# A change to a kernel

A Trainium2 kernel in raw Bass. Each change is traced through the code before it is run; then its result is given, and at the end why.

## The inputs

From the reference program:

~~~python
D_MODEL = 1024
BATCH = 1
SEQ = 1024
DEPTH = 1
GRID_W = 64
MEM_TOKENS = 256
MLSTM_HEADS = 4
MLSTM_QK_DIM = 64
MLSTM_V_DIM = 128
MLSTM_CHUNK = 64
MLSTM_CONV = 5
NA_HEADS = 8
NA_HEAD_DIM = 32
NA_WIN_ROWS = 8
NA_WIN_COLS = 16
MEM_HEADS = 4
MEM_HEAD_DIM = 64
N_BRANCH = 3
D_FF = 4 * D_MODEL
EPS = 1e-6
MLSTM_QK_W = MLSTM_HEADS * MLSTM_QK_DIM
MLSTM_V_W = MLSTM_HEADS * MLSTM_V_DIM
NA_W = NA_HEADS * NA_HEAD_DIM
MEM_W = MEM_HEADS * MEM_HEAD_DIM
IN_SPLITS = (2 * MLSTM_QK_W, MLSTM_V_W, MLSTM_V_W, 2 * MLSTM_HEADS, 2 * MLSTM_HEADS,
             3 * NA_W, MEM_W, N_BRANCH * D_MODEL)
D_IN = sum(IN_SPLITS)
A_DK = 128
A_DV = 128
A_HEADS = D_MODEL // (2 * A_DV)
CONV_K = 4
B_DK = 128
B_DV = 128
B_HEADS = D_MODEL // (2 * B_DV)
ROPE_BASE = 10000.0
CHUNK = 64
N_GROUPS = 8
EXPERTS_PER_GROUP = 8
N_EXPERTS = N_GROUPS * EXPERTS_PER_GROUP
TOP_K = 2
D_EXPERT = 256
A_QK = A_HEADS * A_DK
A_V = A_HEADS * A_DV
A_CONV = 2 * A_QK + A_V
B_QK = B_HEADS * B_DK
def setup_inputs(seed=0):
    out = dict(first_inputs(seed))
    for name, value in second_inputs(seed + 1).items():
        if name != "x":
            out[name + "_2"] = value
    return out
def setup_inputs(seed=0):
    import zlib
    import numpy as np
    out = dict(_drawn_inputs(seed))
    spreads = {}
    factors = {'conv_b': 4.02,
     'b_igate': 8.0,
     'g_na_q': 4.163,
     'g_na_k': 4.412,
     'rpb': 4.382,
     'g_mem': 4.277,
     'g_mem_q': 4.787,
     'g_mem_k': 6.107,
     'attn_norm_2': 3.197,
     'norm_a_2': 6.521,
     'norm_b_2': 8.0,
     'ffn_norm_2': 4.17,
     'final_norm_2': 2.868}
    for name, (base, spread) in spreads.items():
        noise = np.random.default_rng([zlib.crc32(name.encode()), seed]).standard_normal(out[name].shape)
        drawn = base * np.exp(spread * noise) if base else spread * noise
        out[name] = jnp.asarray(drawn.astype(out[name].dtype))
    for name, factor in factors.items():
        out[name] = (out[name] * factor).astype(out[name].dtype)
    return out
~~~

## The kernel

This version passes the check below. Parts that the changes do not touch are left out, as marked.

~~~python
import itertools
import math
from contextlib import ExitStack
import numpy as np
import concourse.bass as bass
from concourse import mybir
ALU = mybir.AluOpType
ACT = mybir.ActivationFunctionType
AX = mybir.AxisListType
F32 = mybir.dt.float32
I32 = mybir.dt.int32
U32 = mybir.dt.uint32
F32R = mybir.dt.float32r
P = 128
BANK = 512
D = 1024
S = 1024
KT = D // P
TT = S // P
# ... lines 20 to 22 left out
M_HEADS, M_QK, M_V, M_CONV = 4, 64, 128, 5
NA_HEADS, NA_HD, GRID_W, WIN_R, WIN_C = 8, 32, 64, 8, 16
MEM_HEADS, MEM_HD = 4, 64
A_HEADS, A_CONV_K = 4, 4
# ... lines 27 to 30 left out
class Steps:
    def __init__(self, nc, ctx, name):
        self.sem = ctx.enter_context(nc.semaphore(name))
        self.count = 0
    def done(self, ins):
        ins.then_inc(self.sem, 1)
        self.count += 1
        return ins
    def settle(self, eng):
        eng.wait_ge(self.sem, self.count)
    def then_wait(self, eng, ins):
        self.done(ins)
        self.settle(eng)
class Chip:
    def __init__(self, nc, ctx, io):
        self.nc, self.io, self.ctx = nc, io, ctx
        self.psum = ctx.enter_context(nc.psum_tensor("banks", [P, 8, BANK], F32))
        self.raw = ctx.enter_context(nc.sbuf_tensor("raw_weights", [P, KT, HALF], F32))
# ... lines 49 to 57 left out
    def bank(self, i, n=BANK, parts=P):
        return self.psum[0:parts, i, 0:n]
    def sb(self, mem, name, shape, dt=F32):
        return mem.enter_context(self.nc.sbuf_tensor(name, shape, dt))
# ... lines 62 to 66 left out
    def sem(self, mem, name):
        return mem.enter_context(self.nc.semaphore(name))
# ... lines 69 to 77 left out
    def parts(self, j):
        return [self.split_ring[:, j % RING, i, :, :] for i in range(2)]
    def wide_parts(self, j):
        return [wide(p) for p in self.parts(j)]
    def split_chunk(self, dve, j):
        if j >= len(self.chunks):
            return
        upper, lower = self.parts(j)
        dve.wait_ge(self.raw_landed, 16 * (j + 1))
        if j >= RING:
            dve.wait_ge(self.used, j - RING + 1)
        take_upper(self.nc.vector, upper, self.raw[:, :, :]).then_inc(self.upper_done, 1)
        dve.wait_ge(self.upper_done, j + 1)
        take_lower(self.nc.vector, lower, self.raw[:, :, :], upper).then_inc(self.split_done, 1)
    def wait_split(self, pe, j):
        pe.wait_ge(self.split_done, j + 1)
# ... lines 94 to 107 left out
C_FFN = C_OUT + 4
C_IN2 = C_FFN + 32
# ... lines 110 to 153 left out
def first_norm(c, name, tiles, n_split, hT, needed, others, w_if):
    nc, n, upper = c.nc, len(tiles), hT[0]
    XS, XN, NB, SOON = 3, 2, 4, 4
    with ExitStack() as mem:
# ... lines 158 to 163 left out
        ss = c.sb(mem, name + "_ss", [P, n])
# ... lines 165 to 171 left out
        copied = c.sem(mem, name + "_copied")
# ... lines 173 to 175 left out
        V = Steps(nc, mem, name + "_dve_steps")
# ... lines 177 to 281 left out
class TileNorm:
# ... lines 283 to 285 left out
        self.ss, self.ms, self.rstd = (c.sb(mem, name + n, [P, TT]) for n in ("_ss", "_ms", "_rstd"))
# ... lines 287 to 295 left out
        self.copied = c.sem(mem, name + "_copied")
# ... lines 297 to 314 left out
    def scale(self, dve, i, x):
# ... lines 316 to 319 left out
    def turn(self, pe, i):
        pe.wait_ge(self.normed, i + 1)
        for g in range(2):
            b = 2 * i + g
            if b >= 4:
                pe.wait_ge(self.copied, b - 3)
            for k in range(4):
                last = self.c.nc.tensor.transpose(self.c.bank(b % 4)[:, k * P:(k + 1) * P],
                                                  self.row(i)[:, (4 * g + k) * P:(4 * g + k + 1) * P], self.c.k["ident"][:, :])
            last.then_inc(self.transposed, 1)
# ... lines 330 to 345 left out
        last = pe.matmul(out, acts[:, k, m * P:(m + 1) * P], w[:, k, :], start=(k == 0), stop=(k == kt - 1))
# ... lines 347 to 349 left out
        last = pe.matmul(out, w[:, k, c0:c0 + P], acts[:, k, t0:t0 + nt], start=(k == 0), stop=(k == kt - 1))
    return last
PASSES = ((0, 0), (0, 1), (1, 0))
def split_tokens(pe, bank, acts, pair, w, kt=KT):
    for a in range(2):
        m = 2 * pair + a
        for k in range(kt):
            for x, y in PASSES:
                last = pe.matmul(bank[:, a * HALF:(a + 1) * HALF], acts[x][:, k, m * P:(m + 1) * P].bitcast(F32R),
                                 w[y][:, k, :].bitcast(F32R), start=(k == 0 and x == y), stop=(k == kt - 1 and x == 1))
    return last
# ... lines 361 to 373 left out
def mlstm_inputs(c, hT, w_if, whole, qk_raw, qkT, v_sb, og, row, dec_row, m_dram, w_dram, stored):
    nc = c.nc
    PAD = M_CONV // 2
    with ExitStack() as mem:
        whole_back = c.sem(mem, "in1_whole_back")
        product = c.sem(mem, "in1_product")
        copied = c.sem(mem, "in1_copied")
# ... lines 381 to 392 left out
        I, X, T1, DCUM, A, M, W, WS = range(8)
        QK = [(2 * half + a, th) for half in range(2) for th in range(2) for a in range(2)]
# ... lines 395 to 399 left out
        def _(pe):
# ... lines 401 to 403 left out
            for i in range(EARLY_QK, 8):
                ch, th = QK[i]
# ... lines 406 to 423 left out
        def _(act):
            for i in range(24):
# ... lines 426 to 451 left out
                if i < 8:
                    ch, th = QK[i]
# ... lines 454 to 460 left out
        def _(dve):
# ... lines 462 to 501 left out
            for ch in range(4):
                if ch == 2:
                    c.split_chunk(dve, C_O)
                for i in range(M_CONV):
# ... lines 506 to 508 left out
                    else:
                        ins = nc.vector.scalar_tensor_tensor(qkT[:, ch, :], src, c.k["conv1"][:, ch, i:i + 1],
# ... lines 511 to 523 left out
def mlstm(c, qk_raw, qkT, v_sb, og, row, work, dec_row, m_dram, w_dram, stored, m_ring):
# ... lines 525 to 529 left out
    with ExitStack() as mem:
# ... lines 531 to 543 left out
        ss, ms, rstd = (part(TT, M_HEADS) for _ in range(3))
# ... lines 545 to 576 left out
        I, X, T1, DCUM, A, M, W, WS = range(8)
# ... lines 578 to 634 left out
                        last = nc.tensor.transpose(c.bank(6 + p % 2)[:, (2 * a + i) * P:(2 * a + i + 1) * P], qkT[:, 2 + i, chunk(j)], c.k["ident"][:, :])
# ... lines 636 to 640 left out
                    last = nc.tensor.transpose(c.bank(m - DONE)[:, h * P:(h + 1) * P], h_of(t, h), c.k["ident"][:, :])
# ... lines 642 to 644 left out
                    nc.tensor.transpose(c.bank(4)[:, which * 64 + m * 8:which * 64 + m * 8 + 8], row(r)[:, chunk(m)], c.k["ident"][0:8, 0:8])
# ... lines 646 to 691 left out
        def _(act):
            act.wait_ge(cols_ready, 2)
            def exps(n):
# ... lines 695 to 698 left out
                for h in range(M_HEADS):
                    last = nc.scalar.activation(weights[:, n % 4, place(h), :], m_ring[:, n % 4, h * P:(h + 1) * P], ACT.Exp,
                                                bias=a_col[:, j, 4 * d + h:4 * d + h + 1], scale=-1.0)
# ... lines 702 to 758 left out
        def _(dve):
# ... lines 760 to 809 left out
            def gate(m):
# ... lines 811 to 834 left out
def attention_inputs(c, whole, hT, memT, naT, v_na, qmT, kmT, v_mem):
# ... lines 836 to 842 left out
    NB, NR, NS, G = 6, 4, 3, 512 // NA_HD
    with ExitStack() as mem:
        raw = c.sb(mem, "at_raw", [P, NR, BANK])
        sq = c.sb(mem, "at_squares", [P, NS, BANK])
        ss = c.sb(mem, "at_ss", [P, n, G])
# ... lines 848 to 851 left out
        V = Steps(nc, mem, "at_dve_steps")
# ... lines 853 to 856 left out
        product = c.sem(mem, "at_product")
# ... lines 858 to 869 left out
        def _(pe):
            def turn(i):
                w = units[i][2]
                pe.wait_ge(normed, i + 1)
                if i >= 2:
                    pe.wait_ge(turned_copied, i - 1)
                for k in range(w // P):
                    last = nc.tensor.transpose(c.bank(NB + i % 2)[:, k * P:(k + 1) * P],
                                               raw[:, i % NR, k * P:(k + 1) * P], c.k["ident"][:, :])
                last.then_inc(turned, 1)
# ... lines 880 to 937 left out
        def _(dve):
# ... lines 939 to 956 left out
            for i, (j, m, w, hd, *_) in enumerate(units):
# ... lines 958 to 966 left out
                for lo, hi, q in ((0, 256, j != C_MEMKV), (256, 512, False)):
                    if lo < w:
                        v = raw[:, i % NR, lo:hi].rearrange("p (g d) -> p g d", d=hd)
                        r = rstd[:, i, lo // hd:hi // hd].unsqueeze(2).to_broadcast([P, 256 // hd, hd])
                        ins = nc.vector.scalar_tensor_tensor(v, v, hd ** -0.5 if q else 1.0, r, ALU.mult, ALU.mult)
# ... lines 972 to 982 left out
def attention(c, naT, v_na, qmT, kmT, v_mem, hnT, hcT, tables):
# ... lines 984 to 989 left out
    NS, NP, NT, MK = 3, 6, 2, MEM // P
# ... lines 991 to 996 left out
    with ExitStack() as mem:
# ... lines 998 to 1013 left out
        copied = c.sem(mem, "at_p_copied")
# ... lines 1015 to 1034 left out
        def _(pe):
# ... lines 1036 to 1054 left out
            def turn(u):
                pe.wait_ge(normed, u + 1)
                for i in range(banks_before[u], banks_before[u + 1]):
                    if i >= NT:
                        pe.wait_ge(copied, i - NT + 1)
                    for k in range(4):
                        if units[u][0] == "mem":
                            p = sc[:, u % NS, k // MK, k % MK * P:(k % MK + 1) * P]
                        else:
                            p = sc[:, u % NS, i - banks_before[u], k * P:(k + 1) * P]
                        last = nc.tensor.transpose(c.bank(4 + i % NT)[:, k * P:(k + 1) * P], p, c.k["ident"][:, :])
                    last.then_inc(turned, 1)
# ... lines 1067 to 1174 left out
def gated_branches(c, hT, branches, lowers, yT):
# ... lines 1176 to 1178 left out
    NB = 4
    with ExitStack() as mem:
# ... lines 1181 to 1186 left out
        gate = c.sb(mem, "br_gate", [P, 3, BANK])
# ... lines 1188 to 1283 left out
def project_norm(c, name, acts, j0, x_sb, residual, gain, whole=None, hT=None, keep=None, logits=None):
    nc = c.nc
    LAG = 3
    with ExitStack() as mem:
# ... lines 1288 to 1290 left out
        product = c.sem(mem, name + "_product")
        added = c.sem(mem, name + "_added")
        x_there = c.sem(mem, name + "_x_there")
        V = Steps(nc, mem, name + "_dve_steps")
# ... lines 1295 to 1427 left out
def ffn(c, hT, x_sb, uT, scratch, gain, x_rows):
    nc = c.nc
    LAG = 3
    with ExitStack() as mem:
        r = c.sb(mem, "ff_relu", [P, 2, BANK])
        norm = TileNorm(c, mem, "ff", scratch[:, 0:TileNorm.SLOTS, :], scratch[:, TileNorm.SLOTS, :])
        product = c.sem(mem, "ff_product")
# ... lines 1435 to 1438 left out
        V = Steps(nc, mem, "ff_dve_steps")
# ... lines 1440 to 1453 left out
        def _(pe):
            for f in range(QUARTERS):
                for i in range(16):
# ... lines 1457 to 1463 left out
                    split_channels(nc.tensor, c.bank(i % 8), hT, (i % 2) * BANK, BANK, c.parts(j), (i // 2 % 2) * P).then_inc(product, 1)
                for n in range(2):
                    for h in range(2):
# ... lines 1467 to 1470 left out
                        for m in range(TT):
# ... lines 1472 to 1476 left out
                            if h:
                                last.then_inc(product, 1)
# ... lines 1479 to 1485 left out
            for i in range(TT - LAG, TT):
                norm.turn(pe, i)
        @block.scalar
        def _(act):
            for f in range(QUARTERS):
                for i in range(16):
                    u = 16 * f + i
                    act.wait_ge(product, 32 * f + i + 1)
# ... lines 1494 to 1508 left out
        def _(dve):
            for f in range(QUARTERS):
                for i in range(16):
# ... lines 1512 to 1515 left out
                    if i == 0 and f:
                        dve.wait_ge(product, 32 * f)
                    V.then_wait(dve, nc.vector.tensor_tensor(square, square, square, ALU.mult))
                    split(dve, nc.vector, V, square, upper, lower).then_inc(squared, 1)
                    if i % 4 == 1:
                        c.split_chunk(dve, C_FFN + 8 * f + i // 4 + 1)
                for n in range(2):
                    last_pass = f == QUARTERS - 1 and n == 1
                    c.split_chunk(dve, C_FFN + 8 * f + 5 + 2 * n)
                    if last_pass:
                        c.split_chunk(dve, C_IN2)
                    for m in range(TT + LAG + 1 if last_pass else TT):
                        u = 16 * f + 8 * n + m
                        if m < TT:
                            dve.wait_ge(product, 32 * f + 16 + 8 * n + m + 1)
# ... lines 1531 to 1535 left out
                            nc.vector.tensor_tensor(x, x, c.bank(m), ALU.add).then_inc(added, 1)
                        if last_pass:
                            if m >= LAG + 1:
                                norm.lowers(dve, m - LAG - 1, hT[0], hT[1])
                            if 1 <= m <= TT:
# ... lines 1541 to 1547 stand in the diff
    with ExitStack() as mem:
        raw = c.sb(mem, "di_raw", [P, 2, PAD + S])
        cv = [conv[:, 2 * i:2 * i + 2, :] for i in range(2)]
        zeroed = c.sem(mem, "di_zeroed")
        wba_split = c.sem(mem, "di_beta_alpha_weights_split")
        w_ba = [c.sb(mem, "di_w_ba_" + n, [P, KT, 8])[:, :, :] for n in ("upper", "lower")]
        small_T = c.sb(mem, "di_beta_alpha_rows", [8, S])
        product = c.sem(mem, "di_product")
        copied = c.sem(mem, "di_copied")
        tap = Steps(nc, mem, "di_taps")
        conv_done = c.sem(mem, "di_conv_done")
        silu_done = c.sem(mem, "di_silu_done")
        turned = c.sem(mem, "di_turned")
# ... lines 1561 to 1568 stand in the diff
            c.load_chunks(sp, C_IN2 + 9)
        @block.tensor
        def _(pe):
            def turn(ch):
                pe.wait_ge(silu_done, ch + 1)
                for g in range(2):
                    b = 2 * ch + g
                    if b >= 4:
                        pe.wait_ge(turned_copied, b - 3)
                    for k in range(4):
                        last = nc.tensor.transpose(c.bank(NB + b % 4)[:, k * P:(k + 1) * P],
                                                   cv[ch % 2][:, g, k * P:(k + 1) * P], c.k["ident"][:, :])
                    last.then_inc(turned, 1)
            g = 0
            for ch in range(NCH):
                if ch % 2 == 0:
                    c.wait_split(pe, C_IN2 + ch // 2)
                for th in range(2):
                    if g >= NB:
                        pe.wait_ge(copied, g - NB + 1)
                    split_channels(nc.tensor, c.bank(g % NB), hT, th * BANK, BANK, c.parts(C_IN2 + ch // 2), ch % 2 * P).then_inc(product, 1)
# ... lines 1590 to 1603 stand in the diff
                for k in range(KT):
                    for x, y in PASSES:
                        last = nc.tensor.matmul(c.bank(g % NB, parts=8), w_ba[x][:, k, :].bitcast(F32R),
                                                hT[y][:, k, th * BANK:(th + 1) * BANK].bitcast(F32R),
# ... lines 1608 to 1617 stand in the diff
            def squares(ch):
                for g in range(2):
                    b = 2 * ch + g
                    act.wait_ge(turned_copied, b + 1)
                    for k in range(4):
                        if 4 * b + k:
                            act.wait_ge(squared, 4 * b + k)
                        nc.scalar.activation(junk[:, :], qkv[:, 4 * g + k, ch * P:(ch + 1) * P], ACT.Square,
                                             accum_out=ss[:, 4 * g + k, ch:ch + 1]).then_inc(squared, 1)
# ... lines 1627 to 1629 left out
            for ch in range(NCH):
                for th in range(2):
                    g = 2 * ch + th
                    act.wait_ge(product, g + 1)
                    if g % 4 == 3:
                        act.sem_inc(c.used, 1)
                    if ch >= 2 and th == 0:
                        act.wait_ge(conv_done, ch - 1)
                    nc.scalar.activation(raw[:, ch % 2, PAD + th * BANK:PAD + (th + 1) * BANK], c.bank(g % NB), ACT.Copy).then_inc(copied, 1)
                    if ch and th == 0:
                        silu(ch - 1)
# ... lines 1641 to 1660 stand in the diff
            def copy(ch):
                for g in range(2):
                    b = 2 * ch + g
                    dve.wait_ge(turned, b + 1)
                    nc.vector.tensor_copy(qkv[:, 4 * g:4 * g + 4, ch * P:(ch + 1) * P],
                                          c.bank(NB + b % 4).rearrange("p (a b) -> p a b", a=4)).then_inc(turned_copied, 1)
            for ch in range(NCH):
                if ch % 2 == 0:
                    c.split_chunk(dve, C_IN2 + ch // 2 + 1)
                if ch == 0:
                    wait_consts(c, dve)
                    split(dve, nc.vector, tap, c.k["w_ba"][:, :, :], w_ba[0], w_ba[1]).then_inc(wba_split, 1)
                dve.wait_ge(copied, 2 * ch + 2)
# ... lines 1674 to 1676 left out
                for i in range(A_CONV_K):
# ... lines 1678 to 1681 left out
                    else:
                        ins = nc.vector.scalar_tensor_tensor(dst, src, w, dst, ALU.mult, ALU.add)
                    if i < A_CONV_K - 1:
                        tap.then_wait(dve, ins)
                ins.then_inc(conv_done, 1)
                if ch:
                    copy(ch - 1)
            copy(NCH - 1)
# ... lines 1690 to 1696 stand in the diff
    return ap.rearrange("p (h d) -> p h d", d=G_DIM)
def per_head(col):
    return col.unsqueeze(2).to_broadcast([P, 4, G_DIM])
def same_for_heads(ap):
    return ap.unsqueeze(1).to_broadcast([P, 4, G_DIM])
def head(ap, h):
    return ap[:, h * G_DIM:(h + 1) * G_DIM]
LEVELS = 6
HB = 64
# ... lines 1706 to 1712 stand in the diff
        def tile(name):
            return c.sb(mem, "dr_" + name, [P, BANK])[:, :]
        kT, qT, kbT, vnew, state, qdT_1 = (tile(n) for n in ("kT", "qT", "kbT", "vnew", "state", "qdT"))
        kb, kbg, qd, gmask = (c.raw[:, 2 * i:2 * i + 2, :].rearrange("p a b -> p (a b)") for i in range(4))
        decT, attnT_0, attnT_1, wTn_0, wTn_1, kdec_0, kdec_1, qdT_0 = (scratch[:, i, :] for i in range(8))
        attnT, wTn, kdec, qdT = (attnT_0, attnT_1), (wTn_0, wTn_1), (kdec_0, kdec_1), (qdT_0, qdT_1)
        M = ring[:, 0:LEVELS * 256].rearrange("p (l n) -> p l n", l=LEVELS)
        AT, F_0, F_1 = (ring[:, 1536 + i * BANK:1536 + (i + 1) * BANK] for i in range(3))
        T, U, X = (ring[:, 3072 + i * 256:3072 + (i + 1) * 256] for i in range(3))
# ... lines 1722 to 1740 stand in the diff
        s = {n: c.sem(mem, "dr_" + n) for n in names}
        block = mem.enter_context(nc.Block())
        def group(ap, gr):
            return ap[:, gr * 2 * HB:(gr + 1) * 2 * HB]
# ... lines 1745 to 1753 left out
        def _(pe):
            def front(m):
                pe.wait_ge(s["gmask"], m + 1)
                if m >= 2:
                    pe.wait_ge(s["state"], m)
                nc.tensor.matmul(c.bank(2), c.k["mask_gt"][:, :], gmask, start=True, stop=True).then_inc(s["decay_sum"], 1)
                k, q = qkv[:, m, BANK:2 * BANK], qkv[:, m, 0:BANK]
# ... lines 1761 to 1763 left out
                for i, (src, ready) in enumerate(((k, "kn"), (kb, "kb"), (q, "qn"), (qd, "qd"))):
# ... lines 1765 to 1767 left out
                    for h in range(H):
                        last = nc.tensor.transpose(head(c.bank(i % 2), h), head(src, h), c.k["ident"][:, :])
                    last.then_inc(s["turned"], 1)
                pe.wait_ge(s["turned_copied"], 4 * m + 2)
                pe.wait_ge(s["dec_exp"], m + 1)
# ... lines 1773 to 1784 left out
            def first_transposes(m):
                for gr in range(GROUPS):
# ... lines 1787 to 1789 left out
                    for h in (2 * gr, 2 * gr + 1):
                        for b in range(2):
                            last = nc.tensor.matmul(blk(c.bank(4 + gr), h % 2, b), blk(U, h, b),
                                                    c.k["ident"][b * HB:(b + 1) * HB, b * HB:(b + 1) * HB], start=True, stop=True,
# ... lines 1794 to 1837 left out
            def new_values(m):
                pe.wait_ge(s["wT"], m + 1)
                pe.wait_ge(s["vb"], m + 1)
# ... lines 1841 to 1843 left out
                vb = qkv[:, m, 2 * BANK:3 * BANK]
                for h in range(H):
                    nc.tensor.matmul(head(c.bank(0), h), head(F[m % 2], h), head(vb, h), start=True, stop=False)
                    last = nc.tensor.matmul(head(c.bank(0), h), head(wTn[m % 2], h), head(state, h), start=False, stop=True)
                last.then_inc(s["v_there"], 1)
            def out_and_state(m):
# ... lines 1850 to 1854 left out
                    nc.tensor.matmul(head(c.bank(1), h), head(qdT[m % 2], h), head(state, h), start=True, stop=False)
                    last = nc.tensor.matmul(head(c.bank(1), h), head(attnT[m % 2], h), head(vnew, h), start=False, stop=True)
                last.then_inc(s["o_there"], 1)
                pe.wait_ge(s["kdec"], m + 1)
# ... lines 1859 to 1865 stand in the diff
            last.then_inc(s["g_sums"], 1)
            pe.wait_ge(s["eg"], 1)
            for m in range(C):
                front(m)
# ... lines 1870 to 1878 left out
                w_rows(m)
            new_values(C - 1)
            out_and_state(C - 1)
        @block.vector
# ... lines 1883 to 1896 stand in the diff
                return ap.rearrange("p (h d) -> p h d", h=2)
            def front(m):
                if m:
                    dve.wait_ge(s["decay_sum"], m)
                nc.vector.tensor_tensor(heads(gmask), same_for_heads(c.k["mask_le"][:, :]), per_head(g[:, m, :]), ALU.mult).then_inc(s["gmask"], 1)
                dve.wait_ge(s["kn"], m + 1)
                if m:
                    dve.wait_ge(s["turned"], 4 * m)
                nc.vector.tensor_tensor(heads(kb), heads(qkv[:, m, BANK:2 * BANK]), per_head(beta[:, m, :]), ALU.mult).then_inc(s["kb"], 1)
                dve.wait_ge(s["qn"], m + 1)
                nc.vector.tensor_tensor(heads(qd), heads(qkv[:, m, 0:BANK]), per_head(eg[:, 0, m, :]), ALU.mult).then_inc(s["qd"], 1)
# ... lines 1908 to 1910 left out
                nc.vector.tensor_tensor(heads(kbg), heads(kb), per_head(eg[:, 0, m, :]), ALU.mult).then_inc(s["kbg"], 1)
# ... lines 1912 to 1915 left out
                V.done(nc.vector.tensor_tensor(AT[0:HB, :], c.psum[0:HB, 2, :], decT[0:HB, :], ALU.mult))
                nc.vector.tensor_tensor(heads(AT)[HB:P, :, 0:HB], c.psum[HB:P, 2, :].rearrange("p (h d) -> p h d", d=G_DIM)[:, :, 0:HB],
                                        heads(decT)[HB:P, :, HB:P], ALU.mult).then_inc(s["AT"], 1)
                for gr in range(GROUPS):
# ... lines 1920 to 1922 left out
                    nc.vector.tensor_tensor(two(group(U, gr)), c.k["ident_blocks"][:, :].unsqueeze(1).to_broadcast([P, 2, HB]),
# ... lines 1924 to 1931 left out
            def update(m, level):
                for gr in range(GROUPS):
# ... lines 1934 to 1942 left out
                    for b in range(2):
                        rows = slice(b * HB, (b + 1) * HB)
                        ins = nc.vector.tensor_tensor(heads(F[m % 2])[rows, 2 * gr:2 * gr + 2, rows], two(group(U, gr))[rows, :, :],
# ... lines 1946 to 1948 left out
                        else:
                            V.done(ins)
# ... lines 1951 to 1955 left out
            def new_state(m):
                dve.wait_ge(s["s_there"], m + 1)
                for h in range(H):
                    ins = nc.vector.scalar_tensor_tensor(head(state, h), head(state, h), eg[:, 2, m, h:h + 1], head(c.bank(2), h),
                                                         ALU.mult, ALU.add)
                ins.then_inc(s["state"], 1)
            def finish(m):
                dve.wait_ge(s["ors"], m + 1)
                for h in range(H):
                    ins = nc.vector.scalar_tensor_tensor(head(o[:, m, :], h), head(c.bank(1), h), ors[:, m, h:h + 1], head(o[:, m, :], h),
# ... lines 1966 to 1976 left out
                for level in range(4, LEVELS):
                    update(m, level)
                corner(m)
            new_state(C - 1)
# ... lines 1981 to 1991 stand in the diff
                act.wait_ge(s["decay_sum"], m + 1)
                if m:
                    act.wait_ge(s["attnT"], m)
                nc.scalar.activation(decT, c.bank(2), ACT.Exp).then_inc(s["dec_exp"], 1)
                for i, dst in enumerate((kT, kbT, qT, qdT[m % 2])):
# ... lines 1997 to 2001 left out
                    nc.scalar.activation(dst, c.bank(i % 2), ACT.Copy).then_inc(s["turned_copied"], 1)
            def vnew_copy(m):
# ... lines 2004 to 2006 left out
                nc.scalar.activation(vnew, c.bank(0), ACT.Copy).then_inc(s["vnew"], 1)
            def x_copy(m, level):
                for gr in range(GROUPS):
                    act.wait_ge(s["X_there"], n_x(m, level, gr))
                    if level < LEVELS:
                        nc.scalar.activation(group(X, gr), c.bank(4 + gr)[:, 0:2 * HB], ACT.Copy).then_inc(s["X"], 1)
                    else:
                        nc.scalar.activation(group(X, gr)[HB:P, :], c.bank(4 + gr)[HB:P, 0:2 * HB], ACT.Copy).then_inc(s["X"], 1)
# ... lines 2015 to 2020 left out
            for m in range(C):
# ... lines 2022 to 2033 left out
                nc.scalar.activation(wTn[m % 2], c.bank(3), ACT.Copy, scale=-1.0).then_inc(s["wT"], 1)
# ... lines 2035 to 2037 left out
        def _(pl):
            G.then_wait(pl, nc.gpsimd.memset(half[:, :], -0.5))
            def normed_keys_queries(m):
                q, k = (qkv[:, m, i * BANK:(i + 1) * BANK] for i in range(2))
                G.then_wait(pl, nc.gpsimd.tensor_scalar(rs[:, m, :], ss[:, m, :], EPS, None, ALU.add))
                G.then_wait(pl, nc.gpsimd.tensor_tensor(rs[:, m, :], rs[:, m, :], half[:, :].to_broadcast([P, 8]), ALU.pow))
                G.then_wait(pl, nc.gpsimd.tensor_scalar(rs[:, m, 0:4], rs[:, m, 0:4], G_DIM ** -0.5, None, ALU.mult))
                nc.gpsimd.tensor_tensor(heads(k), heads(k), per_head(rs[:, m, 4:8]), ALU.mult).then_inc(s["kn"], 1)
                nc.gpsimd.tensor_tensor(heads(q), heads(q), per_head(rs[:, m, 0:4]), ALU.mult).then_inc(s["qn"], 1)
            def roots(m):
                pl.wait_ge(s["o_squared"], 4 * m + 4)
# ... lines 2049 to 2055 stand in the diff
                pl.wait_ge(s["dec_exp"], m + 1)
                nc.gpsimd.tensor_tensor(heads(decT), heads(decT), same_for_heads(c.k["mask_le"][:, :]), ALU.mult).then_inc(s["decT"], 1)
                pl.wait_ge(s["AT"], m + 1)
                for level in range(LEVELS):
                    nc.gpsimd.tensor_tensor(compact(M[:, level, :]), heads(AT)[:, :, 0:HB],
                                            c.k["level_masks"][:, level, :].unsqueeze(1).to_broadcast([P, H, HB]), ALU.mult).then_inc(s["M"], 1)
# ... lines 2062 to 2065 left out
                pl.wait_ge(s["kn"], m + 1)
                nc.gpsimd.tensor_tensor(heads(kdec[m % 2]), heads(k), per_head(eg[:, 1, m, :]), ALU.mult).then_inc(s["kdec"], 1)
                nc.gpsimd.tensor_tensor(heads(v), heads(v), per_head(beta[:, m, :]), ALU.mult).then_inc(s["vb"], 1)
# ... lines 2069 to 2071 left out
def retention_inputs(c, hT, q, k, v, gate, tables):
    nc = c.nc
    cos, sin = tables
    with ExitStack() as mem:
        tmp = c.sb(mem, "ri_tmp", [P, 2, BANK])
        tables_there = c.sem(mem, "ri_tables_there")
        product = c.sem(mem, "ri_product")
        taken = c.sem(mem, "ri_taken")
        turned = c.sem(mem, "ri_rotated")
        V = Steps(nc, mem, "ri_dve_steps")
        block = mem.enter_context(nc.Block())
        FIRST = C_IN2 + 8
# ... lines 2084 to 2089 left out
        def _(pe):
            for n in range(4):
                for r in range(2):
                    j = FIRST + 2 * n + r
                    c.wait_split(pe, j)
                    for m in range(TT):
# ... lines 2096 to 2098 left out
                        if r:
                            last.then_inc(product, 1)
# ... lines 2101 to 2103 left out
        def _(dve):
# ... lines 2105 to 2107 left out
            for n in range(4):
                c.split_chunk(dve, FIRST + 2 * n + 1)
                for m in range(TT):
# ... lines 2111 to 2114 left out
                    else:
                        dve.wait_ge(product, i + 1)
# ... lines 2117 to 2120 left out
                        else:
# ... lines 2122 to 2125 left out
                            for x in range(2):
                                ins = nc.vector.tensor_tensor(heads_of(part)[:, :, x * 64:(x + 1) * 64], halves[:, :, x, :],
# ... lines 2128 to 2139 left out
        def _(act):
            for m in range(TT):
                i = 3 * TT + m
                act.wait_ge(product, i + 1)
                if m == TT - 1:
                    act.sem_inc(c.used, 1)
                nc.scalar.activation(gate[:, m, :], c.bank(m), ACT.Silu).then_inc(taken, 1)
def retention_decay(h):
    return 1.0 - 2.0 ** (-5.0 - h)
def retention(c, q, k, v, o, first, upper, lower):
    nc = c.nc
    H, C = A_HEADS, TT
    with ExitStack() as mem:
# ... lines 2153 to 2162 left out
        G = Steps(nc, mem, "rt_pool_steps")
# ... lines 2164 to 2198 left out
                        last = nc.tensor.transpose(head(c.bank(i), h), head(src[:, m, :], h), c.k["ident"][:, :])
# ... lines 2200 to 2204 left out
                    last = nc.tensor.transpose(head(c.bank(3), h), head(first[:, m, :], h), c.k["ident"][:, :])
# ... lines 2206 to 2211 left out
                    last = nc.tensor.transpose(head(c.bank(7), h), head(o[:, m, :], h), c.k["ident"][:, :])
# ... lines 2213 to 2265 left out
        def _(dve):
# ... lines 2267 to 2269 left out
            def finish(m):
                dve.wait_ge(s["ors"], m + 1)
                for h in range(H):
                    ins = nc.vector.scalar_tensor_tensor(head(o[:, m, :], h), head(c.bank(4 + m % 2), h), ors[:, m, h:h + 1],
# ... lines 2274 to 2281 left out
            for m in range(C):
# ... lines 2283 to 2291 left out
                for h in range(H):
                    ins = nc.vector.scalar_tensor_tensor(head(state, h), head(state, h), retention_decay(h) ** P,
# ... lines 2294 to 2327 left out
        self.gate, self.up, self.down = [], [], []
# ... lines 2329 to 2346 left out
def route(c, lg, experts, weights, of_token, to_pick):
    nc = c.nc
    with ExitStack() as mem:
# ... lines 2350 to 2361 left out
        M = t("M", TT, E)
# ... lines 2363 to 2376 left out
        V = Steps(nc, mem, "ro_dve_steps")
# ... lines 2378 to 2437 left out
            nc.tensor.matmul(c.bank(6)[0:1, E:E + P], ovexp[:, :], c.k["ident"][:, :], start=True, stop=True).then_inc(ovrow_there, 1)
# ... lines 2439 to 2551 left out
def run_experts(c, experts, h_rows, y_rows, of_token, to_pick):
# ... lines 2553 to 2556 left out
    with ExitStack() as mem:
# ... lines 2558 to 2563 left out
        hT = c.sb(mem, "ex_hT", [P, HT, P])
# ... lines 2565 to 2587 left out
        TAIL = halves(LAST)
# ... lines 2589 to 2664 left out
        def _(pe):
            def turn(u, q, n):
                if not isinstance(u, int) or u:
                    pe.wait_ge(xT_ready, u * 2)
                pe.wait_ge(x_there[q], n * 16 + 16)
                pe.sem_inc(passed_pe, 1)
                for k in range(KT):
                    last = nc.tensor.transpose(c.bank(k // 4)[:, k % 4 * P:(k % 4 + 1) * P], xg[:, q, k * P:(k + 1) * P], c.k["ident"][:, :])
                last.then_inc(turned, 1)
# ... lines 2674 to 2690 left out
                    last = nc.tensor.transpose(c.bank(3)[:, f * P:(f + 1) * P], h[:, f * P:(f + 1) * P], c.k["ident"][:, :])
# ... lines 2692 to 2723 left out
            with pe.Fori(0, n_last(pe)) as i:
                u = i + LAST
                parts = [(s, i + n, cols) for s, n, cols in TAIL]
# ... lines 2727 to 2784 left out
def combine(c, x_sb, y_rows, weights, out):
    nc = c.nc
    with ExitStack() as mem:
        g = c.sb(mem, "co_rows", [P, TT, 2, D])
        junk = c.sb(mem, "co_squares", [P, 2, D])
        ss = c.sb(mem, "co_ss", [P, TT])
        rstd = c.sb(mem, "co_rstd", [P, TT])
        half = c.sb(mem, "co_half", [P, 1])
        G = Steps(nc, mem, "co_pool_steps")
# ... lines 2794 to 2849 left out
def build(nc, io, out):
    with ExitStack() as ctx:
# ... lines 2852 to 2861 left out
        upper_0, hT, lower, hT_2 = c.same_place(ctx, ("hT_upper_0", "hT", "hT_lower", "hT_2"), [P, KT, S])
        work = ctx.enter_context(ExitStack())
        ring, dr_ring, c.split_ring = c.same_place(work, ("na_bias_tables", "dr_scratch", "split_weights"), [P, RING, 2, KT, HALF])
        with ExitStack() as b1:
# ... lines 2866 to 2900 left out
            h_parts = [c.sb(work, "hT_upper", [P, KT, S])[:, :, :], lower]
            with ExitStack() as at:
# ... lines 2903 to 2908 left out
                attention_inputs(c, hT, h_parts, memT, naT, v_na, qmT, kmT, v_mem)
                ring = ring.rearrange("p r i k n -> p (r i k n)")
                tables = [ring[:, i * NA_TABLE:(i + 1) * NA_TABLE] for i in range(5)]
                attention(c, naT, v_na, qmT, kmT, v_mem, hnT, hcT, tables)
            with ExitStack() as br:
                yT = c.sb(br, "yT", [P, KT, S])[:, :, :]
                flat_lower = x_lower.rearrange("p t n -> p (t n)").rearrange("p (k n) -> p k n", n=S)
                gated_branches(c, h_parts, [(hmT, io["w_proj_mlstm"]), (hnT, io["w_proj_na"]), (hcT, io["w_proj_mem"])],
                               [flat_lower[:, 0:4, :], flat_lower[:, 4:6, :], flat_lower[:, 6:8, :]], yT)
                project_norm(c, "out1", h_parts, C_OUT, x_sb, x_rows, io["k_g_ffn_row"], whole=yT)
        x2_dram = nc.dram_tensor("x2_rows", (S, D), F32, kind="Internal").ap()
        with ExitStack() as ff:
            scratch, u_upper = c.same_place(ff, ("ff_scratch", "uT_upper"), [P, KT, S])
            u_lower = c.sb(ff, "uT_lower", [P, KT, S])[:, :, :]
            ffn(c, h_parts, x_sb, [u_upper, u_lower], scratch, io["k_attn_norm_row"], x2_dram)
        recycle_semaphores(c)
        second = ctx.enter_context(ExitStack())
        place_later(c, second, [
            ("level_masks", [P, LEVELS, HB]), ("ident_blocks", [P, HB]), ("w_ba", [P, KT, 8]), ("conv2", [P, 12, A_CONV_K]),
            ("norm_a", [P, P]), ("norm_b", [P, BANK]), ("a_log", [P, 4]), ("dt_bias", [P, 4]), ("q_decay", [P, 4]),
            ("k_decay", [P, 4])])
        y_rows = nc.dram_tensor("y_rows", (2 * S, D), F32, kind="Internal").ap()
        o_a, o_b = x_sb[:, :, 0:BANK], x_sb[:, :, BANK:D]
        with ExitStack() as dr:
# ... lines 2933 to 2940 stand in the diff
                tables = c.sb(tb, "t_cos", [P, TT, P]), c.sb(tb, "t_sin", [P, TT, P])
                retention_inputs(c, h_parts, q, k, v, o_b, tables)
            retention(c, q, k, v, o_b, o_a, h_parts[0], h_parts[1])
        h_rows = nc.dram_tensor("h_rows", (S, D), F32, kind="Internal").ap()
# ... lines 2945 to 2950 left out
        project_norm(c, "out2", h_parts, C_OUT2, x_sb, x2_dram, io["k_ffn_norm_row"], hT=hT_2, keep=h_rows, logits=logits)
# ... lines 2952 to 3015 left out
    return np.ascontiguousarray(np.repeat(g, P, axis=0))
# ... lines 3017 to 3079 left out
~~~

## The check

Each version is built for the chip and then run in the instruction-level simulator with its race detector on. The run must end, and the outputs must be finite and agree with the reference within bounds. A version can fail by a data race, a semaphore race, a deadlock, NaN or inf, wrong values, a read of memory that it has not written, or a refusal by the build. The simulator fills memory that was never written with NaN and refuses most reads of bytes that still belong to an earlier tile. The race detector takes semaphore waits and drains, with what follows from them, as order. Queue order serves between TensorE's matmuls and transposes, except in the row-tile case below; on another engine it does not order a compute instruction's write after an earlier compute instruction's read, whatever the distance. It also counts as data races, when nothing orders them, two engines on one PSUM bank and 32-partition quadrant, reads included; two matmuls from different row tiles of one tiling mode into one bank and quadrant; and two Pool instructions in which different Q7 cores both read or both write the same 16 partitions, the cores being counted from each operand's start partition. A wait on an engine's compute instruction covers its earlier compute instructions. Most reads of SBUF or PSUM bytes last written under another tensor's name are refused, padding included.

## Change 1, to the kernel above

~~~diff
--- before.py
+++ after.py
@@ -1541,7 +1541,7 @@
                                 norm.scale(dve, m - 1, x_sb[:, m - 1, :])
                         elif m == 1:
                             c.split_chunk(dve, C_FFN + 8 * f + 6 + 2 * n)
-def delta_inputs(c, hT, qkv, gate, small, ss, conv):
+def delta_inputs(c, hT, qkv, gate, small, ss, conv, beta, g_log, ea):
     nc = c.nc
     PAD = A_CONV_K - 1
     NCH = 12
@@ -1561,8 +1561,15 @@
         turned_copied = c.sem(mem, "di_turned_copied")
         squared = c.sem(mem, "di_squared")
         junk = c.sb(mem, "di_junk", [P, G_DIM])
+        t1, t2 = (c.sb(mem, "di_" + n, [P, TT, A_HEADS])[:, :, :] for n in ("t1", "t2"))
+        abs_ready = c.sem(mem, "di_abs_ready")
+        ea_ready = c.sem(mem, "di_ea_ready")
+        exp_ready = c.sem(mem, "di_exp_ready")
+        log_ready = c.sem(mem, "di_log_ready")
         block = mem.enter_context(nc.Block())
         NB = 4
+        SMALL_ROWS = 2 * NCH + 2
+        SMALL = SMALL_ROWS + 2
         @block.sync
         def _(sp):
             load_awaited(c, sp)
@@ -1590,14 +1597,7 @@
                     g += 1
                 if ch:
                     turn(ch - 1)
-            for m in range(TT):
-                pe.wait_ge(copied, g - NB + 1)
-                if m % 4 == 0:
-                    c.wait_split(pe, C_IN2 + 6 + m // 4)
-                split_tokens(nc.tensor, c.bank(g % NB), hT, m % 4, c.parts(C_IN2 + 6 + m // 4)).then_inc(product, 1)
-                g += 1
-                if m == 0:
-                    turn(NCH - 1)
+            turn(NCH - 1)
             pe.wait_ge(wba_split, 1)
             for th in range(2):
                 pe.wait_ge(copied, g - NB + 1)
@@ -1608,10 +1608,18 @@
                                                 start=(k == 0 and x == y), stop=(k == KT - 1 and x == 1))
                 last.then_inc(product, 1)
                 g += 1
-            pe.wait_ge(copied, g)
             for m in range(TT):
-                last = nc.tensor.transpose(c.bank(g % NB)[:, m * 8:(m + 1) * 8], small_T[:, m * P:(m + 1) * P], c.k["ident"][0:8, 0:8])
-            last.then_inc(product, 1)
+                if m == 1:
+                    pe.wait_ge(copied, SMALL_ROWS)
+                    for t in range(TT):
+                        last = nc.tensor.transpose(c.bank(g % NB)[:, t * 8:(t + 1) * 8], small_T[:, t * P:(t + 1) * P], c.k["ident"][0:8, 0:8])
+                    last.then_inc(product, 1)
+                    g += 1
+                pe.wait_ge(copied, g - NB + 1)
+                if m % 4 == 0:
+                    c.wait_split(pe, C_IN2 + 6 + m // 4)
+                split_tokens(nc.tensor, c.bank(g % NB), hT, m % 4, c.parts(C_IN2 + 6 + m // 4)).then_inc(product, 1)
+                g += 1
         @block.scalar
         def _(act):
             act.wait_ge(zeroed, 1)
@@ -1641,20 +1649,30 @@
                 if 2 <= ch < 10:
                     squares(ch - 2)
             silu(NCH - 1)
+            g = 2 * NCH
+            for th in range(2):
+                act.wait_ge(product, g + 1)
+                nc.scalar.activation(small_T[:, th * BANK:(th + 1) * BANK], c.bank(g % NB, parts=8), ACT.Copy).then_inc(copied, 1)
+                g += 1
             for m in range(TT):
-                g = 2 * NCH + m
+                if m == 1:
+                    act.wait_ge(product, g + 1)
+                    nc.scalar.activation(small[:, :, :], c.bank(g % NB)[:, 0:8 * TT].rearrange("p (t n) -> p t n", n=8), ACT.Copy).then_inc(copied, 1)
+                    g += 1
+                    act.wait_ge(copied, SMALL)
+                    nc.scalar.activation(beta[:, :, :], small[:, :, 0:A_HEADS], ACT.Sigmoid)
+                    nc.scalar.activation(ea[:, :], c.k["a_log"][:, :], ACT.Exp).then_inc(ea_ready, 1)
+                if m == 2:
+                    act.wait_ge(abs_ready, 1)
+                    nc.scalar.activation(t2, t2, ACT.Exp, scale=-1.0).then_inc(exp_ready, 1)
+                    act.wait_ge(exp_ready, 1)
+                    nc.scalar.activation(t2, t2, ACT.Ln, bias=1.0).then_inc(log_ready, 1)
                 act.wait_ge(product, g + 1)
                 if m % 4 == 3:
                     act.sem_inc(c.used, 1)
                 nc.scalar.activation(gate[:, m % 4 * 2:m % 4 * 2 + 2, m // 4 * HALF:(m // 4 + 1) * HALF],
                                      c.bank(g % NB).rearrange("p (t n) -> p t n", t=2), ACT.Silu).then_inc(copied, 1)
-            g = 2 * NCH + TT
-            for th in range(2):
-                act.wait_ge(product, g + 1)
-                nc.scalar.activation(small_T[:, th * BANK:(th + 1) * BANK], c.bank(g % NB, parts=8), ACT.Copy).then_inc(copied, 1)
                 g += 1
-            act.wait_ge(product, g + 1)
-            nc.scalar.activation(small[:, :, :], c.bank(g % NB)[:, 0:8 * TT].rearrange("p (t n) -> p t n", n=8), ACT.Copy).then_inc(copied, 1)
         @block.vector
         def _(dve):
             nc.vector.memset(raw[:, :, 0:PAD], 0.0).then_inc(zeroed, 1)
@@ -1690,7 +1708,17 @@
             for n in range(2):
                 c.split_chunk(dve, C_IN2 + 7 + n)
             for m in range(TT):
-                dve.wait_ge(copied, 2 * NCH + 4 + m // 2 + 1)
+                if m == 0:
+                    dve.wait_ge(copied, SMALL)
+                    tap.then_wait(dve, nc.vector.tensor_tensor(t1, small[:, :, A_HEADS:2 * A_HEADS],
+                                                               c.k["dt_bias"][:, :].unsqueeze(1).to_broadcast([P, TT, A_HEADS]), ALU.add))
+                    nc.vector.scalar_tensor_tensor(t2, t1, -1.0, t1, ALU.mult, ALU.max).then_inc(abs_ready, 1)
+                    dve.wait_ge(log_ready, 1)
+                    dve.wait_ge(ea_ready, 1)
+                    tap.then_wait(dve, nc.vector.scalar_tensor_tensor(t1, t1, 0.0, t2, ALU.max, ALU.add))
+                    nc.vector.scalar_tensor_tensor(g_log[:, :, :], t1, -1.0, ea[:, :].unsqueeze(1).to_broadcast([P, TT, A_HEADS]),
+                                                   ALU.mult, ALU.mult)
+                dve.wait_ge(copied, SMALL + 4 + m // 2)
                 v = gate[:, m, :].rearrange("p (h d) -> p h d", d=P)
                 nc.vector.tensor_tensor(v, v, c.k["norm_a"][:, :].unsqueeze(1).to_broadcast([P, 4, P]), ALU.mult)
 def heads(ap):
@@ -1706,7 +1734,7 @@
 GROUPS = 2
 def compact(ap):
     return ap.rearrange("p (h d) -> p h d", d=HB)
-def delta_rule(c, qkv, o, small, ss, scratch, ring):
+def delta_rule(c, qkv, o, ss, scratch, ring, beta, g):
     nc = c.nc
     H, C = A_HEADS, TT
     with ExitStack() as mem:
@@ -1722,19 +1750,13 @@
         F = (F_0, F_1)
         rs = c.sb(mem, "dr_rs", [P, C, 8])
         half = c.sb(mem, "dr_half", [P, 1])
-        beta = c.sb(mem, "dr_beta", [P, C, H])
-        g = c.sb(mem, "dr_g", [P, C, H])
-        t1 = c.sb(mem, "dr_t1", [P, C, H])
-        t2 = c.sb(mem, "dr_t2", [P, C, H])
-        ea = c.sb(mem, "dr_ea", [P, H])
         eg = c.sb(mem, "dr_eg", [P, 3, C, H])
         oss = c.sb(mem, "dr_oss", [P, C, H])
         ors = c.sb(mem, "dr_ors", [P, C, H])
         junk = c.sb(mem, "dr_junk", [P, G_DIM])
         V = Steps(nc, mem, "dr_dve_steps")
-        A = Steps(nc, mem, "dr_act_steps")
         G = Steps(nc, mem, "dr_pool_steps")
-        names = ["alpha", "abs", "log", "g", "g_sums", "eg", "kn", "qn", "kdec", "vb", "gmask", "decay_sum", "dec_exp",
+        names = ["g_sums", "eg", "kn", "qn", "kdec", "vb", "gmask", "decay_sum", "dec_exp",
                  "decT", "kb", "kbg", "qd", "turned", "turned_copied", "A_there", "attn_there", "AT", "attnT", "M", "U",
                  "T_there", "T", "X_there", "X", "XU_there", "F_diagonal", "F_zero", "F", "w_there", "wT", "v_there", "vnew", "o_there",
                  "o_squared", "ors", "s_there", "state", "o_done"]
@@ -1859,7 +1881,6 @@
                 for h in range(H):
                     last = nc.tensor.matmul(head(c.bank(2), h), head(kdec[m % 2], h), head(vnew, h), start=True, stop=True)
                 last.then_inc(s["s_there"], 1)
-            pe.wait_ge(s["g"], 1)
             for i, mask in enumerate((c.k["mask_le"], c.k["mask_gt"], c.k["ones"])):
                 last = nc.tensor.matmul(c.bank(7)[:, i * C * H:(i + 1) * C * H], mask[:, :],
                                         g[:, :, :].rearrange("p c h -> p (c h)"), start=True, stop=True)
@@ -1883,14 +1904,6 @@
         def _(dve):
             nc.vector.memset(state, 0.0).then_inc(s["state"], 1)
             nc.vector.memset(ring[:, 2048:3072], 0.0).then_inc(s["F_zero"], 1)
-            x = small[:, :, H:2 * H]
-            V.then_wait(dve, nc.vector.tensor_tensor(t1[:, :, :], x, c.k["dt_bias"][:, :].unsqueeze(1).to_broadcast([P, C, H]), ALU.add))
-            nc.vector.scalar_tensor_tensor(t2[:, :, :], t1[:, :, :], -1.0, t1[:, :, :], ALU.mult, ALU.max).then_inc(s["abs"], 1)
-            dve.wait_ge(s["log"], 1)
-            V.then_wait(dve, nc.vector.scalar_tensor_tensor(t1[:, :, :], t1[:, :, :], 0.0, t2[:, :, :], ALU.max, ALU.add))
-            nc.vector.scalar_tensor_tensor(g[:, :, :], t1[:, :, :], -1.0, ea[:, :].unsqueeze(1).to_broadcast([P, C, H]),
-                                           ALU.mult, ALU.mult).then_inc(s["g"], 1)
-            dve.wait_ge(s["g"], 1)
             dve.wait_ge(s["F_zero"], 1)
             dve.wait_ge(s["eg"], 1)
             def two(ap):
@@ -1981,11 +1994,6 @@
             finish(C - 1)
         @block.scalar
         def _(act):
-            nc.scalar.activation(beta[:, :, :], small[:, :, 0:H], ACT.Sigmoid).then_inc(s["alpha"], 1)
-            A.done(nc.scalar.activation(ea[:, :], c.k["a_log"][:, :], ACT.Exp))
-            act.wait_ge(s["abs"], 1)
-            A.then_wait(act, nc.scalar.activation(t2[:, :, :], t2[:, :, :], ACT.Exp, scale=-1.0))
-            nc.scalar.activation(t2[:, :, :], t2[:, :, :], ACT.Ln, bias=1.0).then_inc(s["log"], 1)
             act.wait_ge(s["g_sums"], 1)
             nc.scalar.activation(eg[:, :, :, :].rearrange("p a c h -> p (a c h)"), c.bank(7)[:, 0:3 * C * H], ACT.Exp).then_inc(s["eg"], 1)
             def front(m):
@@ -2049,7 +2057,6 @@
                 G.then_wait(pl, nc.gpsimd.tensor_scalar(ors[:, m, :], oss[:, m, :], 1.0 / G_DIM, EPS, ALU.mult, ALU.add))
                 nc.gpsimd.tensor_tensor(ors[:, m, :], ors[:, m, :], half[:, :].to_broadcast([P, H]), ALU.pow).then_inc(s["ors"], 1)
             normed_keys_queries(0)
-            pl.wait_ge(s["alpha"], 1)
             pl.wait_ge(s["eg"], 1)
             for m in range(C):
                 k, v = (qkv[:, m, i * BANK:(i + 1) * BANK] for i in (1, 2))
@@ -2933,8 +2940,10 @@
             qkv = c.sb(dr, "qkv_a", [P, TT, 3 * BANK])
             small = c.sb(dr, "beta_alpha", [P, TT, 8])
             ss = c.sb(dr, "dr_ss", [P, TT, 8])
-            delta_inputs(c, h_parts, qkv, o_a, small, ss, o_b)
-            delta_rule(c, qkv, o_a, small, ss, o_b, dr_ring[:, 1, :, :, :].rearrange("p i k n -> p (i k n)"))
+            beta, g = (c.sb(dr, "dr_" + n, [P, TT, A_HEADS]) for n in ("beta", "g"))
+            ea = c.sb(dr, "dr_ea", [P, A_HEADS])
+            delta_inputs(c, h_parts, qkv, o_a, small, ss, o_b, beta, g, ea)
+            delta_rule(c, qkv, o_a, ss, o_b, dr_ring[:, 1, :, :, :].rearrange("p i k n -> p (i k n)"), beta, g)
         with ExitStack() as rt:
             q, k, v = (c.sb(rt, "rt_" + n, [P, TT, BANK]) for n in "qkv")
             with ExitStack() as tb:
~~~

### Trace

1. The diff, hunk by hunk.
 - `delta_inputs` gains the parameters `beta, g_log, ea`.
 - It gains tiles `t1, t2` [P,8,4], semaphores `abs_ready`, `ea_ready`, `exp_ready`, `log_ready`, and constants `SMALL_ROWS` = 2*12+2 = 26 and `SMALL` = 28.
 - PE: `turn(NCH - 1)` and the two 8-row `w_ba` products now come before the gate products. The `small_T` transposes sit inside the gate loop at m == 1.
 - ACT: the `small_T` copies come first. The `small` copy, Sigmoid and Exp of `a_log` run at m == 1, and Exp and Ln of `t2` at m == 2, before the gate copies of those trips.
 - DVE: the softplus chain runs at m == 0 of the last loop, and the `copied` threshold becomes `SMALL + 4 + m // 2`.
 - `delta_rule` loses this arithmetic, four semaphores and `A`, and takes `beta, g`.
 - The caller allocates `beta`, `g` and `ea` in `dr`.

2. PE and ACT unit numbers. Units 0..23 are the conv products, with `product` and `copied` reaching 24. Units 24 and 25 (banks 0, 1) are the 8-row products; PE waits for `copied` >= 21 and 22, and units 20 and 21 are then drained. Gate m=0 is unit 26, bank 2, waiting for 23. At m == 1 PE waits `copied` >= 26, so both `small_T` copies are complete; the transposes go to bank 3, last drained as unit 23 (`copied` 24). Gate m=1 is unit 28, bank 0, waiting for 25. Gate m=7 is unit 34, bank 2, waiting for 31. ACT walks g the same way: 24, 25, 26, then 27 for `small`, then 28 to 34. The numbering agrees.

3. New ACT reads. Does Sigmoid read `small` before it lands? The `small` copy raises `copied` to 28, and `act.wait_ge(copied, SMALL)` waits for 28. `t2` is written by the DVE op that raises `abs_ready`; ACT waits for it before Exp, and `exp_ready` separates Exp from Ln. DVE waits on `log_ready` and `ea_ready` before it reads `t2` and `ea`. These reads are ordered. `t1` is read after `tap.then_wait`, with `small` covered by `copied` >= 28.

4. The DVE gate waits. Gate copy for m' raises `copied` to 27 for m'=0, then 28+m' for m' >= 1. DVE tile m needs columns from both halves: the row pair index m//2 and m//2 + 4, as the ACT destination is `m % 4 * 2` with half `m // 4`. So copy m' = 4 + m//2 is needed, and its value is 32 + m//2. The wait is `SMALL + 4 + m // 2` = 32 + m//2. It is exact.

5. Does moving `turn(NCH - 1)` stall PE? It waits `silu_done` >= 12; ACT's `silu(NCH - 1)` comes ahead of its copy loop and needs `conv_done` from DVE, which needs only `copied` 24. Nothing there depends on the later units.

6. Now the position of `abs_ready` on DVE. It sits after these unchanged lines:
`for n in range(2):` / `c.split_chunk(dve, C_IN2 + 7 + n)`.
So DVE must get through the splits of chunks C_IN2+7 and C_IN2+8 before it can raise `abs_ready`. `split_chunk` has `if j >= RING: dve.wait_ge(self.used, j - RING + 1)`. Which `used` count does it need, and does ACT supply it before its own wait on `abs_ready`? The value of `RING` is in left-out lines, so it must come from printed sizes.

7. Size of `RING`. `dr_ring[:, 1, ...]` requires at least 2. Per partition while `delta_inputs` runs:
 - `h_parts`, two [P,8,1024] tensors: 65,536 bytes.
 - `x_sb`, which holds `o_a` and `o_b`, [P,8,1024]: 32,768.
 - `qkv_a` [P,8,1536]: 49,152.
 - `raw_weights` [P,8,256]: 8,192 (a bank of 512 holds two `HALF` pieces).
 - `di_raw`, 2*(3+1024)*4: 8,216.
 - `di_beta_alpha_rows`, 4,096.
These sum to 167,960. Each ring slot is 2*8*256*4 = 16,384. With three slots the sum is 217,112, above the 212,992 bytes (about 208 KiB) that the Trainium skill's SBUF page gives as usable per partition on trn2, before any constants. With two slots it is 200,728. The previous version, which held these same tensors, builds; so `RING` is 2.

8. The counts with `RING` = 2. Chunk C_IN2+7 needs `used` >= C_IN2+6, that is, chunk C_IN2+5 released. ACT releases conv chunks at `g % 4 == 3`, the sixth at g = 23, so this split passes. Chunk C_IN2+8 needs `used` >= C_IN2+7, that is, chunk C_IN2+6 released. That chunk feeds gate m = 0..3, and ACT releases it at `if m % 4 == 3: act.sem_inc(c.used, 1)`, at m == 3. Could another printed line raise `used` earlier? PE and DVE in `delta_inputs` show none, and one increment per chunk is what the threshold counts.

9. Run ACT. At m = 0 it copies unit 26. At m = 1 it does the `small` copy, Sigmoid, Exp of `a_log`, and the copy of unit 28 (`copied` 29). At m = 2 it stops at `act.wait_ge(abs_ready, 1)`, before the m = 3 increment. DVE stands in `split_chunk(C_IN2 + 8)` waiting for that increment, and `abs_ready` comes from the instructions after it. Neither can move. PE issues units 29, 30 and, with `copied` >= 28 and 29 satisfied for units 31 and 32, runs on until unit 33, which asks `copied` >= 30. PE then stops too. PE supplies neither missing increment, since `used` here comes from ACT.

10. Could the earlier order have had this cycle? There ACT's gate loop held no wait on DVE, so m == 3 was always reached. The dependence is new.

11. `delta_rule`. The removed `wait_ge` lines are those on `s["g"]`, `s["alpha"]`, `s["abs"]` and `s["log"]`; `beta` and `g` now come from the previous `Block`. `g_log`'s last write carries no semaphore, so its order rests on the end of the block, which is not printed. Both tensors are written under the names that are read.

12. Weighing. The numbering, banks and new reads hold up. The cycle between ACT at m == 2 and DVE in the second split does not depend on schedule: both streams are in order and no other increment is printed. It is met in `delta_inputs`, ahead of anything in `delta_rule`. The remaining doubt is only the unprinted `RING`, fixed indirectly by space. The forecast is a deadlock.

Verdict before the run: it deadlocks (chance of passing: 6 in 100).

### Result

The version deadlocked.

~~~text
DeadlockException: Deadlock detected!
simulate(): machine quiescent with 49 timeline(s) still parked — deadlock:
  core 0 I-14319: parked on SemWait { wait: SyncWait { sync_type: semaphore, id: 234, ant_name: Some("di_copied"), wait_mode: sem_ge_imm, wait_value: Some(30), wait_reg: None }, receive_overhead_ns: 29 }
  core 0 I-143
~~~

## Trying a fix

Steps 8 and 9 found it: `di_copied` at 30 is PE's wait for unit 33, the end of that cycle; the message is cut at its second timeline. A repair must raise `abs_ready` before the split of C_IN2 + 8, but keep C_IN2 + 7 ahead.

~~~diff
--- before.py
+++ after.py
@@ -1706,6 +1706,5 @@
                     copy(ch - 1)
             copy(NCH - 1)
-            for n in range(2):
-                c.split_chunk(dve, C_IN2 + 7 + n)
+            c.split_chunk(dve, C_IN2 + 7)
             for m in range(TT):
                 if m == 0:
@@ -1719,4 +1718,5 @@
                     nc.vector.scalar_tensor_tensor(g_log[:, :, :], t1, -1.0, ea[:, :].unsqueeze(1).to_broadcast([P, TT, A_HEADS]),
                                                    ALU.mult, ALU.mult)
+                    c.split_chunk(dve, C_IN2 + 8)
                 dve.wait_ge(copied, SMALL + 4 + m // 2)
                 v = gate[:, m, :].rearrange("p (h d) -> p h d", d=P)
~~~

Behind the split of C_IN2 + 7, the softplus chain now needs from other engines only `copied` at 28 and ACT's two results, so ACT reaches m == 3 and releases the slot for C_IN2 + 8. Gate m = 4 still finds C_IN2 + 7 split. The chunk order and the counts stay, and no tile is added. What remains is a fault in `delta_rule` that the deadlock hid, since its removed waits rest on the unprinted end of a block; that is a small risk. Chance of passing: 88 in 100.

The patched version passed the check.

The pass confirms the cure, though the patched version was not run on a chip. No order beyond need is added: the second split waited for m == 3 anyway, so nothing of the change is given up, and no other printed place needs mending. The try calls PE's wait for unit 33 "the end of that cycle": PE is a victim outside it, as step 9 has PE supply neither increment. The try's "must" is also too strong. By the printed lines, ACT's wait for `abs_ready` could instead have moved behind the release at m == 3, and the split of C_IN2 + 7 could also follow the softplus chain, if it stays ahead of the split of C_IN2 + 8; neither form was run.

## Why change 1 failed

The rule is in the code: a wait must not precede, on its own engine, what its increment depends on. Before the change the chain ran in `delta_rule`, a later block than both splits and all gate copies. A chip would hang too: the Trainium skill's page on hangs lists an unsatisfiable set of semaphore waits as a usual cause.

The trace in hindsight. The forecast was right, by the right cause. Steps 8 and 9 decided it.

Step 5 is false where it says DVE "needs only `copied` 24" for the last `conv_done`. DVE also passes `c.split_chunk` of `C_IN2 + 6` at ch = 10, needing `used` of `C_IN2 + 5` (given at g = 19), and `copy(9)`, needing `turned` 20. Both are met, so its conclusion stands.

Step 7 inferred `RING` = 2 from sizes because its value is left out; the deadlock agrees, since three slots would have let the second split pass. Step 11 left open the order of `g_log` across blocks; the patched version keeps that unsignalled write and passes the check.

To carry over. When a wait on another engine is added, follow the awaited increment back through the waits ahead of it: neither the engine that supplies it nor any engine that it waits for in turn may first need an increment that the waiting engine gives only after the new wait. A ring slot released later in the same loop, as here, is one such increment.
